# A change to a kernel

A Trainium2 kernel in Tile for eight cores. Each change is traced through the code before it is run; then its result is given, and at the end why.

## The inputs

From the reference program:

~~~python
D_MODEL = 1024
BATCH = 1
SEQ = 1024
DEPTH = 2
GRID_W = 64
EPS = 1e-6
ROPE_THETA = 10000.0
Q_BLOCK = 128
MLA_HEADS = 6
MLA_NOPE = 64
MLA_ROPE = 32
MLA_V = 64
MLA_QK = MLA_NOPE + MLA_ROPE
Q_LORA = 256
KV_LORA = 128
MLA_WIDTH = MLA_HEADS * MLA_V
NA_HEADS = 6
NA_DIM = 64
NA_WIDTH = NA_HEADS * NA_DIM
NA_KR_MAX = 8
NA_KC = 16
DIFF_HEADS = 4
DIFF_QK = 32
DIFF_V = 2 * DIFF_QK
DIFF_WIDTH = DIFF_HEADS * DIFF_V
MIX_WIDTH = MLA_WIDTH + NA_WIDTH + DIFF_WIDTH
IN_SIZES = (Q_LORA, KV_LORA, MLA_ROPE, 3 * NA_WIDTH, 3 * DIFF_WIDTH, MLA_WIDTH, NA_WIDTH, DIFF_WIDTH)
N_IN = sum(IN_SIZES)
IN_SPLITS = tuple(sum(IN_SIZES[:i + 1]) for i in range(len(IN_SIZES) - 1))
kernel_name = "hybrid_mla_natten_diff_encoder"
_drawn_inputs = setup_float32
def setup_float32(seed: int = 0) -> dict:
    key = jax.random.key(0)
    ks = jax.random.split(key, 24)
    f32 = jnp.float32
    L = DEPTH
    def nrm(k, shape, s):
        return jax.random.normal(k, shape, f32) * s
    def gain(k, shape):
        return 1.0 + 0.05 * jax.random.normal(k, shape, f32)
    return {
        "x": jax.random.normal(ks[0], (BATCH, SEQ, D_MODEL), f32),
        "c": jax.random.normal(ks[1], (BATCH, D_MODEL), f32),
        "ada_w": nrm(ks[2], (L, D_MODEL, 3 * D_MODEL), 0.5 * D_MODEL ** -0.5),
        "ada_b": nrm(ks[3], (L, 3 * D_MODEL), 0.02),
        "norm_g": gain(ks[4], (L, D_MODEL)),
        "w_in": nrm(ks[5], (L, D_MODEL, N_IN), D_MODEL ** -0.5),
        "q_lat_g": gain(ks[6], (L, Q_LORA)),
        "w_uq": nrm(ks[7], (L, Q_LORA, MLA_HEADS * MLA_QK), Q_LORA ** -0.5),
        "kv_lat_g": gain(ks[8], (L, KV_LORA)),
        "w_ukv": nrm(ks[9], (L, KV_LORA, MLA_HEADS * (MLA_NOPE + MLA_V)), KV_LORA ** -0.5),
        "mla_q_g": gain(ks[10], (L, MLA_QK)),
        "mla_k_g": gain(ks[11], (L, MLA_QK)),
        "na_q_g": gain(ks[12], (L, NA_DIM)),
        "na_k_g": gain(ks[13], (L, NA_DIM)),
        "na_rpb": nrm(ks[14], (L, NA_HEADS, 2 * NA_KR_MAX - 1, 2 * NA_KC - 1), 0.1),
        "diff_q_g": gain(ks[15], (L, DIFF_QK)),
        "diff_k_g": gain(ks[16], (L, DIFF_QK)),
        "lam_q1": nrm(ks[17], (L, DIFF_QK), 0.1),
        "lam_k1": nrm(ks[18], (L, DIFF_QK), 0.1),
        "lam_q2": nrm(ks[19], (L, DIFF_QK), 0.1),
        "lam_k2": nrm(ks[20], (L, DIFF_QK), 0.1),
        "subln_g": gain(ks[21], (L, DIFF_V)),
        "w_out": nrm(ks[22], (L, MIX_WIDTH, D_MODEL), MIX_WIDTH ** -0.5),
    }
def setup_float32(seed=0):
    import zlib
    import numpy as np
    out = dict(_drawn_inputs(seed))
    spreads = {}
    factors = {'ada_b': 4.734,
     'norm_g': 7.898,
     'q_lat_g': 8.0,
     'w_uq': 4.107,
     'kv_lat_g': 8.0,
     'mla_q_g': 8.0,
     'mla_k_g': 8.0,
     'na_q_g': 8.0,
     'na_k_g': 8.0,
     'na_rpb': 8.0,
     'diff_q_g': 8.0,
     'diff_k_g': 8.0,
     'lam_q1': 8.0,
     'lam_k1': 8.0,
     'lam_q2': 8.0,
     'lam_k2': 8.0,
     'subln_g': 8.0}
    for name, (base, spread) in spreads.items():
        noise = np.random.default_rng([zlib.crc32(name.encode()), seed]).standard_normal(out[name].shape)
        drawn = base * np.exp(spread * noise) if base else spread * noise
        out[name] = __import__('jax').numpy.asarray(drawn.astype(out[name].dtype))
    for name, factor in factors.items():
        out[name] = (out[name] * factor).astype(out[name].dtype)
    return out
def setup_inputs():
    return {k: jnp.asarray(v).astype(jnp.bfloat16) for k, v in setup_float32(0).items()}
~~~

## The kernel

This version passes the check below. Parts that the changes do not touch are left out, as marked.

~~~python
import math
import ml_dtypes
import numpy as np
import concourse.bass as bass
from concourse import mybir
from concourse.expressions import smax, smin
F32 = mybir.dt.float32
F16 = mybir.dt.float16
BF = mybir.dt.bfloat16
AF = mybir.ActivationFunctionType
ALU = mybir.AluOpType
AX = mybir.AxisListType
ET = mybir.EngineType
EPS = 1e-6
GROUP = [list(range(8))]
def input_shard_spec():
    a = ("core_a", "core_b", "hbm")
    return {"x": (None, a, None), "ada_w": (None, None, a), "ada_b": (None, a)}
def _mask_table():
    m = np.full((8, 128, 5, 128), -1e30, np.float32)
    p = np.arange(128)
    for c in range(8):
# ... lines 23 to 44 left out
    rope = np.concatenate([co, co, -si, si], axis=1).astype(np.float32)
# ... lines 46 to 52 left out
def kernel(tc, ins, outs):
    nc = tc.nc
    out = outs[0]
    V, A, G, PE, SP = nc.vector, nc.scalar, nc.gpsimd, nc.tensor, nc.sync
# ... lines 57 to 65 left out
    rp_d = [nc.dram_tensor(f"rpad{l}", [94, 127], BF) for l in range(2)]
    scr_d = nc.dram_tensor("scratch", [4, 8], F16)
    gn_d = nc.dram_tensor("gath_na", [8, 128, 1158], F16)
# ... lines 69 to 74 left out
    with st:
        cp = st.enter_context(tc.tile_pool(name="const", bufs=1))
        wk = st.enter_context(tc.tile_pool(name="work", bufs=1))
        gp = st.enter_context(tc.tile_pool(name="gath", bufs=1))
        ps = st.enter_context(tc.psum_pool(name="ps", bufs=1))
        st.enter_context(tc.manual_schedule(engines={ET.SP}))
        def pS(shape=(128, 512), dt=F32, name="pS"):
            return ps.tile(list(shape), dt, name=name, tag="s", bufs=3)
        def pT(shape=(128, 512), dt=F32, name="pT"):
            return ps.tile(list(shape), dt, name=name, tag="t", bufs=3)
        def small(shape, dt=F32, name="sm"):
            return ps.tile(list(shape), dt, name=name, tag="sm", bufs=2)
        def tl(shape, dt=F32, name="t", tag=None, bufs=1):
            return wk.tile(list(shape), dt, name=name, tag=tag or name, bufs=bufs)
        def bc(ap, shape):
            return ap.broadcast_to(list(shape))
        vrow = cp.tile([22, 128], BF, name="vrow")
        A.dma_start(vrow[0:8, :], ins["c"][0].rearrange("(k p) -> k p", p=128))
        identb = cp.tile([128, 128], BF, name="identb")
        SP.dma_start(identb[:], identb_d[:, :])
        A.dma_start(vrow[8:14, :], ins["ada_b"].rearrange("l (k p) -> (l k) p", p=128))
        x_tok = cp.tile([128, 1024], BF, name="x_tok")
        SP.dma_start(x_tok[:], ins["x"][0])
        A.dma_start(vrow[14:22, :], ins["norm_g"][0].rearrange("(k p) -> k p", p=128))
        def load_ada(l):
            t = tl([128, 8, 384], BF, name=f"ada{l}", tag="wD" if l == 0 else "bt")
            SP.dma_start(t[:], ins["ada_w"][l].rearrange("(k p) n -> p k n", p=128))
            return t
        ada = {0: load_ada(0)}
        sel = cp.tile([6, 384], F16, name="sel")
        SP.dma_start(sel[:], sel_d[:, :])
        ident16 = cp.tile([128, 128], F16, name="ident16")
        SP.dma_start(ident16[:], ident16_d[:, :])
        ident32 = cp.tile([128, 128], F32, name="ident32")
        SP.dma_start(ident32[:], ident_d[:, :])
        WG = {"A": (1824, 2336), "B": (0, 416), "C": (800, 1568), "D": (416, 800), "E": (1568, 1824), "F": (2336, 3360)}
        def load_w(l, g):
            a, b = WG[g]
            t = tl([128, 8, b - a], BF, name=f"w{g}{l}", tag=f"w{g}")
            src = ins["w_in"][l].rearrange("(k p) n -> p k n", p=128)[:, :, a:b]
            if b - a > 512:
                m = (b - a) // 2
                SP.dma_start(t[:, :, 0:m], src[:, :, 0:m])
                SP.dma_start(t[:, :, m:], src[:, :, m:])
            else:
                SP.dma_start(t[:], src)
            return t
        def load_wout(l):
            t = tl([128, 8, 1024], BF, name=f"wout{l}", tag="wF")
            src = ins["w_out"][l].rearrange("(k p) n -> p k n", p=128)
            SP.dma_start(t[:, 4:8], src[:, 4:8])
            SP.dma_start(t[:, 0:4], src[:, 0:4])
            return t
        def load_lat(l):
            ukv = tl([128, 768], BF, name=f"ukv{l}", tag="ukv")
            SP.dma_start(ukv[:], ins["w_ukv"][l])
            uq = tl([128, 2, 576], BF, name=f"uq{l}", tag="uq")
            SP.dma_start(uq[:], ins["w_uq"][l].rearrange("(k p) n -> p k n", p=128))
            return uq, ukv
        grow = tl([1, 2, 576], BF, name="grow", tag="r", bufs=2)
        go = {"mla_q_g": 0, "mla_k_g": 96, "na_q_g": 192, "na_k_g": 256, "diff_q_g": 320, "diff_k_g": 352, "subln_g": 384,
              "lam_q1": 448, "lam_k1": 480, "lam_q2": 512, "lam_k2": 544}
        rope = cp.tile([128, 64], F32, name="rope")
        G.dma_start(rope[:], rope_d[bass.ds(pid * 128, 128), :])
        for nm in ("diff_k_g", "mla_k_g", "diff_q_g", "mla_q_g", "na_k_g", "na_q_g"):
            n = ins[nm].shape[-1]
            G.dma_start(grow[0:1, :, go[nm]:go[nm] + n], ins[nm].rearrange("(a l) n -> a l n", a=1))
        W = {0: {}, 1: {}}
        ng = {}
        W[0]["A"] = load_w(0, "A")
        onesb = cp.tile([1, 128], BF, name="onesb")
        V.memset(onesb[:], 1.0)
        eps = cp.tile([128, 1], F32, name="eps")
# ... lines 148 to 150 left out
        vec = cp.tile([128, 22], F32, name="vec")
        V.tensor_copy(vec[:], pv_[:])
        sc = cp.tile([128, 8], F32, name="sc")
        sc2 = cp.tile([128, 8, 2], F16, name="sc2")
        A.activation(sc[:], vec[:, 0:8], AF.Exp, scale=-1.0)
        V.tensor_scalar(sc[:], sc[:], 1e30, 1.0, ALU.min, ALU.add)
        V.reciprocal(sc[:], sc[:])
        V.tensor_tensor(sc[:], sc[:], vec[:, 0:8], ALU.mult)
        V.tensor_copy(sc2[:, :, 0], sc[:])
        V.tensor_tensor(sc2[:, :, 1], sc[:], sc2[:, :, 0], ALU.subtract)
        modg = {}
        def mod_exchange(l):
            modg[l] = tl([6, 8, 128], F16, name=f"modg{l}", tag="modg")
            pm = small([128, 3, 2], name="pmod")
            for q in range(3):
                for k in range(8):
                    PE.matmul(pm[:, q, :], ada[l][:, k, q * 128:(q + 1) * 128], sc2[:, k, :], start=(k == 0), stop=(k == 7))
            mc = tl([128, 3], name="mc")
            V.tensor_tensor(mc[:], pm[:, :, 0], vec[:, 8 + 3 * l:11 + 3 * l], ALU.add)
            V.tensor_tensor(mc[:], mc[:], pm[:, :, 1], ALU.add)
            m2 = tl([128, 3, 2], F16, name="m2")
            V.tensor_copy(m2[:, :, 0], mc[:])
            V.tensor_tensor(m2[:, :, 1], mc[:], m2[:, :, 0], ALU.subtract)
            pmt = small([6, 128], F16, name="pmodT")
            PE.transpose(pmt[:], m2[:].rearrange("p q t -> p (q t)"), ident16[:])
            modr = tl([6, 128], F16, name="modr")
            V.tensor_copy(modr[:], pmt[:])
            with tc.collective(replica_groups=GROUP, shared_outs=[modg[l][:]], sems=1) as c_:
                inc = c_.remote_dma_broadcast_einops(modg[l][:], modr[:], remote_sem=c_.sems[0], repeat="R p f -> S p R f")
                c_.wait_inc(c_.sems[0], inc, acquire=[modg[l][:]])
        def mod_bc(dst, l, which, half):
            for i in range(4):
                r_, q = divmod(8 * which + 4 * half + i, 3)
                PE.matmul(dst[:, i * 128:(i + 1) * 128], sel[:, q * 128:(q + 1) * 128], modg[l][:, r_, :], start=True, stop=True)
        def rstd(ss, name, bias=None, newton=False):
            n = ss.shape[-1]
            r = tl([128, n], name=name, tag="rs", bufs=6)
            A.activation(r[:], ss, AF.Ln, bias=eps[:] if bias is None else bias)
            A.activation(r[:], r[:], AF.Exp, scale=-0.5)
            if newton:
                m = tl([128, n], name=name + "m", tag="rsm", bufs=4)
                a = tl([128, n], name=name + "a", tag="rsa", bufs=4)
                G.tensor_scalar(m[:], ss, EPS if bias is None else bias, 0.5, ALU.add, ALU.mult)
                G.tensor_tensor(a[:], r[:], r[:], ALU.mult)
                G.tensor_tensor(a[:], a[:], m[:], ALU.mult)
                G.tensor_scalar(a[:], a[:], -1.0, 1.5, ALU.mult, ALU.add)
                G.tensor_tensor(r[:], r[:], a[:], ALU.mult)
            return r
        def w4(name):
            return tl([128, 1024], name=name, tag="w4", bufs=2)
        mod_exchange(0)
        SP.dma_start(scr_d[0:1, 0:1], modg[0][0:1, 0, 0:1])
        junk = tl([128, 1024], BF, name="junk", tag="hlT")
        xss = tl([128, 1], name="xss")
        A.activation(junk[:], x_tok[:], AF.Square, scale=1.0 / 32, accum_out=xss[:])
        xr = rstd(xss[:], "xr", newton=True)
        xn = w4("xn")
        xnT = tl([128, 1024], name="xnT", tag="x1")
        for a in range(2):
            s_ = slice(a * 512, (a + 1) * 512)
            V.tensor_scalar(xn[:, s_], x_tok[:, s_], xr[:], None, ALU.mult)
            pt = pS(name="pxT")
            for k in range(4):
                c0 = a * 512 + k * 128
                PE.transpose(pt[:, k * 128:(k + 1) * 128], xn[:, c0:c0 + 128], ident32[:])
            (A.copy if a else V.tensor_copy)(xnT[:, s_], pt[:])
        W[0]["E"] = load_w(0, "E")
        rt_ = {}
        for l in range(2):
            rt_[l] = cp.tile([94, 31], BF, name=f"rpt{l}")
            V.memset(rt_[l][:], 0.0)
            SP.dma_start(rt_[l][2:92, :], ins["na_rpb"][l].rearrange("h d u -> (h d) u"))
        W[0]["B"] = load_w(0, "B")
        latg = cp.tile([128, 2, 384], BF, name="latg")
        def load_latg(l):
            SP.dma_start(latg[:, l, 256:384], ins["kv_lat_g"][l:l + 1, :].broadcast_to([128, 128]))
            SP.dma_start(latg[:, l, 0:256], ins["q_lat_g"][l:l + 1, :].broadcast_to([128, 256]))
        load_latg(0)
        W[0]["uq"], W[0]["ukv"] = load_lat(0)
        W[0]["C"] = load_w(0, "C")
        W[0]["D"] = load_w(0, "D")
        ada[1] = load_ada(1)
        mask = cp.tile([128, 640], BF, name="mask")
        G.dma_start(mask[:], mask_d[bass.ds(pid, 1), :, :].rearrange("a p n -> (a p) n"))
        for nm in ("subln_g", "lam_q1", "lam_k1", "lam_q2", "lam_k2"):
            n = ins[nm].shape[-1]
            G.dma_start(grow[0:1, :, go[nm]:go[nm] + n], ins[nm].rearrange("(a l) n -> a l n", a=1))
        flip = cp.tile([128, 128], BF, name="flip")
        SP.dma_start(flip[:], flip_d[:, :])
        seln = cp.tile([128, 768], F16, name="seln")
        SP.dma_start(seln[:], seln_d[:, :])
        mt = cp.tile([128, 8, 98], F16, name="mt")
        G.memset(mt[:], 0.0)
        mTn = [cp.tile([128, 128], F16, name=f"mTn{i}") for i in range(2)]
        for t in mTn:
            G.memset(t[:], 0.0)
        gb, RT, neglam, lam_init = [], [], [], []
        for l in range(2):
            g_ = cp.tile([128, 576], BF, name=f"gb{l}")
            for a, b in ((0, 512), (512, 576)):
                pg = pT(name="pg")
                PE.matmul(pg[:, 0:b - a], onesb[:], grow[0:1, l, a:b], start=True, stop=True)
                A.copy(g_[:, a:b], pg[:, 0:b - a])
            gb.append(g_)
            rt = {}
            for nm, o in (("dk", 352), ("dq", 320), ("mk", 160), ("mq", 64)):
                c_ = cp.tile([128, 64], F32, name=f"rt_{nm}{l}")
                G.tensor_tensor(c_[:, 0:32], g_[:, o:o + 32], rope[:, 0:32], ALU.mult)
                G.tensor_tensor(c_[:, 32:48], g_[:, o + 16:o + 32], rope[:, 32:48], ALU.mult)
                G.tensor_tensor(c_[:, 48:64], g_[:, o:o + 16], rope[:, 48:64], ALU.mult)
                rt[nm] = c_
            RT.append(rt)
            lv = cp.tile([128, 64], F32, name=f"lv{l}")
            ls = cp.tile([128, 2], F32, name=f"ls{l}")
            G.tensor_tensor(lv[:, 0:32], g_[:, 448:480], g_[:, 480:512], ALU.mult)
            G.tensor_tensor(lv[:, 32:64], g_[:, 512:544], g_[:, 544:576], ALU.mult)
            V.tensor_reduce(ls[:], lv[:].rearrange("p (a n) -> p a n", a=2), AX.X, ALU.add)
            A.activation(ls[:], ls[:], AF.Exp)
            nl = cp.tile([128, 1], F32, name=f"nl{l}")
            li = 0.8 - 0.6 * math.exp(-0.3 * l)
            V.tensor_tensor(nl[:], ls[:, 1:2], ls[:, 0:1], ALU.subtract)
            V.tensor_scalar(nl[:], nl[:], -li, None, ALU.add)
            neglam.append(nl)
            lam_init.append(li)
        gd = gp.tile([128, 8, 1284], F16, name="gd")
        gm = gp.tile([128, 8, 1926], F16, name="gm")
        sd = gp.tile([128, 1284], F16, name="sd")
        sm_ = gp.tile([128, 1926], F16, name="sm_")
        sn = gp.tile([128, 1158], F16, name="sn")
# ... lines 280 to 283 left out
        G.memset(sm_[96:128, 0:1536], 64.0)
        for v_ in (sd_v, sm_v, sn_v):
            G.memset(v_[:, :, 64:65], 1.0)
        for l in range(2):
            rp_ = tl([94, 127], BF, name=f"rpp{l}")
            V.memset(rp_[:], 0.0)
            V.tensor_scalar(rp_[:, 48:79], rt_[l][:, ::-1], 8.0, None, ALU.mult)
            SP.dma_start(rp_d[l][:, :], rp_[:])
        def bias_table(l):
            bt = tl([128, 5, 6, 128], BF, name=f"bt{l}", tag="bt")
            for j in range(5):
                for kr in range(2):
                    for qr in range(2):
                        base = rp_d[l][bass.ds(dr0 + (2 * j + kr - qr), 1), :]
                        src = bass.AP(base.tensor, base.offset, [[1, 64], [15 * 127, 6], [1, 64]])
                        SP.dma_start(bt[kr * 64:(kr + 1) * 64, j, :, qr * 64:(qr + 1) * 64], src)
            for j in range(5):
                G.tensor_tensor(bt[:, j, :, :], bt[:, j, :, :],
                                bc(mask[:, j * 128:(j + 1) * 128].unsqueeze(1), [128, 6, 128]), ALU.add)
            return bt
        BT = {}
        def hT_pair(l):
            hhT = tl([128, 1024], F16, name=f"hhT{l}", tag="hhT")
            hlT = tl([128, 1024], F16, name=f"hlT{l}", tag="hlT") if l == 0 else None
            return hhT, hlT
        pmc = small([128, 24], name="pmc")
        for r_ in range(8):
            PE.matmul(pmc[:, 3 * r_:3 * r_ + 3], modg[0][:, r_, :], sel[:, ::128], start=True, stop=True)
        A0 = tl([128, 8], name="A0")
        B0 = tl([128, 8], name="B0")
        V.scalar_tensor_tensor(A0[:], pmc[:, 8:16], 1.0, vec[:, 14:22], ALU.add, ALU.mult)
        V.tensor_copy(B0[:], pmc[:, 0:8])
        hT0 = hT_pair(0)
        h32 = w4("h32")
        for k in range(8):
            c_ = slice(k * 128, (k + 1) * 128)
            (G if k % 4 == 3 else V).tensor_scalar(h32[:, c_], xnT[:, c_], A0[:, k:k + 1], B0[:, k:k + 1], ALU.mult, ALU.add)
            A.activation(hT0[0][:, c_], xnT[:, c_], AF.Identity, bias=B0[:, k:k + 1], scale=A0[:, k:k + 1])
            if k % 4 == 3:
                s_ = slice((k - 3) * 128, (k + 1) * 128)
                V.tensor_tensor(hT0[1][:, s_], h32[:, s_], hT0[0][:, s_], ALU.subtract)
        def layer(l, hT):
            w = W[l]
            two = l == 0
            hh, hl = hT
            g_ = gb[l]
            def proj(dst, wt, a, b, lo):
                lo = lo if two else 0
                for k in range(8):
                    PE.matmul(dst, hh[:, k * 128:(k + 1) * 128], wt[:, k, a:b], start=(k == 0), stop=(k == 7 and not lo))
                if lo:
                    for k in range(8):
                        PE.matmul(dst[:, 0:lo], hl[:, k * 128:(k + 1) * 128], wt[:, k, a:a + lo], start=False, stop=(k == 7))
            def sums(srcs, H, d, n, name):
                sq = tl([128, H, d], name="sq" + name, tag="sq")
                o = 0
                for s_ in srcs:
                    k = s_.shape[1]
                    A.activation(sq[:, o:o + k], s_, AF.Square, scale=n ** -0.5)
                    o += k
                ss = tl([128, H], name="ss" + name, tag="ss", bufs=4)
                V.tensor_reduce(ss[:], sq[:], AX.X, ALU.add)
                return ss
            def rope_raw(dst, src, tab, H, name, eng=V):
                u = tl([128, H, 32], name="ru" + name, tag="ru", bufs=2)
                v4 = src.rearrange("p h (a e) -> p h a e", a=2)
                eng.tensor_tensor(u[:].rearrange("p h (a e) -> p h a e", a=2), v4[:, :, ::-1, :],
                                bc(tab[:, 32:64].rearrange("p (a e) -> p a e", a=2).unsqueeze(1), [128, H, 2, 16]), ALU.mult)
                eng.tensor_tensor(dst, src, bc(tab[:, 0:32].unsqueeze(1), [128, H, 32]), ALU.mult)
                eng.tensor_tensor(dst, dst, u[:], ALU.add)
            def scaled(r, rs, H, d, hi, lo, eng):
                rb = bc(rs[:].unsqueeze(2), [128, H, d])
                if not two:
                    eng.tensor_tensor(hi, r, rb, ALU.mult)
                    return
                t = tl([128, H, d], name="tsc", tag="tsc", bufs=2)
                eng.tensor_tensor(t[:], r, rb, ALU.mult)
                A.copy(hi, t[:])
                eng.tensor_tensor(lo, t[:], hi, ALU.subtract)
            def transposes(dst, src_of, n, rows, eng):
                pt = small([128, 1024], F16, name="ptr")
                for i in range(n):
                    PE.transpose(pt[0:rows, i * 128:(i + 1) * 128], src_of(i), ident16[:])
                eng(dst, pt[0:rows, 0:n * 128])
# ... lines 368 to 371 left out
            kd = pa[:, 0:256].rearrange("p (u d) -> p u d", d=32)
            ss = sums([kd], 8, 32, 32, "dk")
            r = tl([128, 8, 32], name="rdk", tag="r", bufs=2)
            rope_raw(r[:], kd, RT[l]["dk"], 8, "dk")
            rs = rstd(ss[:], "rsdk", newton=two)
            pav = pT(name="pdv")
            proj(pav[:, 0:256], w["A"], 256, 512, 0)
            A.copy(sd_v[:, :, 0:64], pav[:, 0:256].rearrange("p (h e) -> p h e", e=64))
            if two:
                kst = tl([128, 8, 96], F16, name="kst", tag="hx", bufs=3)
                scaled(r[:], rs, 8, 32, kst[:, :, 0:32], kst[:, :, 32:64], V)
                G.tensor_copy(kst[:, :, 64:96], kst[:, :, 0:32])
                transposes(sd[0:96, 0:1024], lambda i: kst[:, i, :], 8, 96, V.tensor_copy)
# ... lines 385 to 397 left out
            qd = pq[:, 0:256].rearrange("p (u d) -> p u d", d=32)
            ss = sums([qd], 8, 32, 32, "dq")
            qc = tl([128, 8, 32], name="qc", tag="qc")
            A.copy(qc[:], qd)
            r = tl([128, 8, 32], name="rdq", tag="r", bufs=2)
            rope_raw(r[:], qc[:], RT[l]["dq"], 8, "dq", G)
            rs = rstd(ss[:], "rsdq", newton=two)
            qst = tl([128, 8, 96], F16, name="qst", tag="hx", bufs=3)
            if two:
                scaled(r[:], rs, 8, 32, qst[:, :, 0:32], qst[:, :, 64:96], G)
                G.tensor_copy(qst[:, :, 32:64], qst[:, :, 0:32])
            else:
# ... lines 410 to 414 left out
            transposes(qdT[0:96].rearrange("p u t -> p (u t)"), lambda i: qst[:, i, :], 8, 96, A.copy)
            pb = pT(name="plat")
            proj(pb[:, 0:416], w["B"], 0, 416, 416)
            sql = tl([128, 416], name="sql", tag="sq")
            ssl = tl([128, 3], name="ssl", bufs=2)
            A.activation(sql[:, 0:256], pb[:, 0:256], AF.Square, scale=1.0 / 16, accum_out=ssl[:, 0:1])
            A.activation(sql[:, 256:384], pb[:, 256:384], AF.Square, scale=128 ** -0.5, accum_out=ssl[:, 1:2])
            A.activation(sql[:, 384:416], pb[:, 384:416], AF.Square, scale=96 ** -0.5, accum_out=ssl[:, 2:3])
            rl_ = rstd(ssl[:, 0:2], "rslat", newton=two)
            lat = tl([128, 384], F32 if two else F16, name=f"lat{l}", tag="tsc", bufs=2)
            for i, (a, b) in enumerate(((256, 384), (0, 256))):
                V.scalar_tensor_tensor(lat[:, a:b], pb[:, a:b], rl_[:, 1 - i:2 - i], latg[:, l, a:b], ALU.mult, ALU.mult)
            kr = tl([128, 1, 32], name="kr")
            rope_raw(kr[:], pb[:, 384:416].rearrange("p (h e) -> p h e", h=1), RT[l]["mk"], 1, "mk")
            kb = tl([128, 1], name="kb")
            V.tensor_scalar(kb[:], ssl[:, 2:3], EPS, None, ALU.add)
            if two:
                lat2 = tl([128, 2, 384], F16, name="lat2", tag="hx", bufs=3)
# ... lines 433 to 445 left out
            kv = [p_[:, 0:384].rearrange("p (h e) -> p h e", e=128) for p_ in pk]
            ss = sums([v_[:, :, 0:64] for v_ in kv], 6, 64, 96, "mk")
            r = tl([128, 6, 96], name="rmk", tag="r", bufs=2)
            for i in range(2):
                h3 = slice(3 * i, 3 * i + 3)
                V.tensor_tensor(r[:, h3, 0:64], kv[i][:, :, 0:64], bc(g_[:, 96:160].unsqueeze(1), [128, 3, 64]), ALU.mult)
                A.copy(sm_v[:, h3, 0:64], kv[i][:, :, 64:128])
            G.tensor_copy(r[:, :, 64:96], bc(kr[:], [128, 6, 32]))
            rs = rstd(ss[:], "rsmk", bias=kb[:], newton=two)
            kh = tl([128, 6, 96], F16, name="kh", tag="hx", bufs=3)
            kl = tl([128, 6, 96], F16, name="kl", tag="hx2", bufs=2) if two else None
            scaled(r[:], rs, 6, 96, kh[:], kl[:] if two else None, V)
            if two:
                transposes(sm_[0:96, 0:768], lambda i: kh[:, i, :], 6, 96, A.copy)
                transposes(sm_[0:96, 768:1536], lambda i: kl[:, i, :], 6, 96, V.tensor_copy)
                cc.remote_dma_broadcast_einops(gm[:], sm_[:], remote_sem=cc.sems[1], repeat="R p f -> S p R f")
            else:
                transposes(sm_[0:96, 768:1536], lambda i: kh[:, i, :], 6, 96, V.tensor_copy)
# ... lines 464 to 467 left out
            proj(pnv[:, 0:384], w["C"], 384, 768, 0)
            A.copy(sn_v[:, :, 0:64], pnv[:, 0:384].rearrange("p (h e) -> p h e", e=64))
            def na_head(p_, o, name, hi, lo, eng):
                src = p_[:, 0:384].rearrange("p (h e) -> p h e", e=64)
                ss = sums([src], 6, 64, 64, name)
                r = tl([128, 6, 64], name="r" + name, tag="r", bufs=2)
                V.tensor_tensor(r[:], src, bc(g_[:, o:o + 64].unsqueeze(1), [128, 6, 64]), ALU.mult)
                rs = rstd(ss[:], "rs" + name, newton=two)
                scaled(r[:], rs, 6, 64, hi, lo, eng)
            nk = tl([128, 6, 128], F16, name="nk", tag="hx", bufs=3)
            na_head(pn, 256, "nk", nk[:, :, 0:64], nk[:, :, 64:128], V)
            if two:
                transposes(sn[:, 0:768], lambda i: nk[:, i, :], 6, 128, A.copy)
            else:
                G.memset(sn[64:128, 0:768], 64.0)
                transposes(sn[0:64, 0:768], lambda i: nk[:, i, 0:64], 6, 64, A.copy)
            cc.remote_dma_broadcast_einops(gn_d[:, :, :], sn[:], remote_sem=cc.sems[2], repeat="R p f -> S R p f")
            cc.wait_inc(cc.sems[0], 16, acquire=[gd[:]])
            cc.wait_inc(cc.sems[1], 16, acquire=[gm[:]])
            cc.wait_inc(cc.sems[2], 16, acquire=[gn_d[:, :, :]])
            coll.__exit__(None, None, None)
            if two:
                BT[0] = bias_table(0)
                W[0]["F"] = load_w(0, "F")
            kna = tl([128, 5, 1158], F16, name=f"kna{l}", tag="wC")
            SP.dma_start(kna[:], gn_d[bass.ds(p0, 5), :, :].rearrange("j p f -> p j f"))
            pu = [pS(name="pu0"), pT(name="pu1")]
            for i in range(2):
                n = 0
                for o in ((0, 384) if two else (0,)):
# ... lines 498 to 504 left out
            for i in range(2):
                A.copy(qc[:, 3 * i:3 * i + 3], qm[i])
            r = tl([128, 6, 96], name="rmq", tag="r", bufs=2)
            G.tensor_tensor(r[:, :, 0:64], qc[:, :, 0:64], bc(g_[:, 0:64].unsqueeze(1), [128, 6, 64]), ALU.mult)
            rope_raw(r[:, :, 64:96], qc[:, :, 64:96], RT[l]["mq"], 6, "mq", G)
            rs = rstd(ss[:], "rsmq", newton=two)
            qh = tl([128, 6, 96], F16, name="qh", tag="hx", bufs=3)
            ql = tl([128, 6, 96], F16, name="ql", tag="hx2", bufs=2) if two else None
            scaled(r[:], rs, 6, 96, qh[:], ql[:] if two else None, G)
            qhT = tl([128, 6, 128], F16, name="qhT", tag="qhT")
            transposes(qhT[0:96].rearrange("p u t -> p (u t)"), lambda i: qh[:, i, :], 6, 96, A.copy)
            if two:
                qlT = tl([128, 6, 128], F16, name="qlT", tag="qlT")
# ... lines 518 to 530 left out
            else:
                G.memset(q1[:, :, 64:96], 0.0)
                na_head(pnq, 192, "nq", q1[:, :, 0:64], None, V)
                transposes(q1T[0:96].rearrange("p u t -> p (u t)"), lambda i: q1[:, i, 0:96], 6, 96, A.copy)
            gs, gt = w4("gs"), w4("gt")
            sg = tl([128, 1024], F16, name="sg")
            for a in range(2):
                s_ = slice(a * 512, (a + 1) * 512)
                pg = (pS, pT)[a](name="pgate")
                proj(pg[:], w["F"], a * 512, (a + 1) * 512, 0)
                A.copy(gs[:, s_], pg[:])
                G.tensor_scalar(gs[:, s_], gs[:, s_], -60.0, 0.0, ALU.max, ALU.add)
                A.activation(gt[:, s_], gs[:, s_], AF.Exp, scale=-1.0)
                A.activation(gt[:, s_], gt[:, s_], AF.Ln, bias=1.0)
                A.activation(gt[:, s_], gt[:, s_], AF.Exp, scale=-1.0)
            G.tensor_tensor(sg[:, 0:768], gt[:, 0:768], gs[:, 0:768], ALU.mult)
            G.tensor_scalar(gs[:, 768:1024], gs[:, 768:1024], 1.0 - lam_init[l], 0.0, ALU.mult, ALU.add)
            for h in range(4):
                c_ = slice(768 + 64 * h, 832 + 64 * h)
                G.tensor_tensor(gs[:, c_], gs[:, c_], g_[:, 384:448], ALU.mult)
            G.tensor_tensor(sg[:, 768:1024], gt[:, 768:1024], gs[:, 768:1024], ALU.mult)
            wo = load_wout(l)
            if two:
                load_latg(1)
                ng[1] = tl([128, 1024], BF, name="ng1", tag="ng")
                SP.dma_start(ng[1][:], ins["norm_g"][1:2, :].broadcast_to([128, 1024]))
                for g in "AB":
                    W[1][g] = load_w(1, g)
                W[1]["uq"], W[1]["ukv"] = load_lat(1)
                W[1]["E"] = load_w(1, "E")
            gbc = tl([128, 1024], name="gbc")
            for a in range(2):
                p_ = pT(name="pgb")
                mod_bc(p_, l, 2, a)
                A.copy(gbc[:, a * 512:(a + 1) * 512], p_[:])
            AB = None
            if two:
                W[1]["D"] = load_w(1, "D")
                mod_exchange(1)
                AB = w4("A2"), w4("B2")
                for a in range(2):
                    s_ = slice(a * 512, (a + 1) * 512)
                    psc, psh = pT(name="psc"), pT(name="psh")
                    mod_bc(psc, 1, 1, a)
                    mod_bc(psh, 1, 0, a)
                    V.scalar_tensor_tensor(AB[0][:, s_], psc[:], 1.0, ng[1][:, s_], ALU.add, ALU.mult)
                    A.copy(AB[1][:, s_], psh[:])
            ocat = tl([128, 1024], F16, name="ocat", tag="hk")
            oT = tl([128, 1024], F16, name="oT", tag="hlT")
            bt = BT[l]
            mxs = {}
            def S(kind, u):
                if kind not in mxs:
                    mxs[kind] = tl([128, 8, 2], name="mx" + kind, tag="mx", bufs=3)
                mx = mxs[kind]
# ... lines 586 to 629 left out
            def P_of(pt_, n, scale):
                P = tl([128, 512], F16, name="P", tag="P", bufs=4)
                A.activation(P[:, 0:n], pt_[:, 0:n], AF.Exp, scale=scale)
                return P
            def ST(kind, u, pv):
                if kind == "n":
                    for j0, j1 in ((0, 3), (3, 5)):
# ... lines 637 to 649 left out
                        P = P_of(s_, n, 0.125)
# ... lines 651 to 653 left out
                for a in range(2):
# ... lines 655 to 669 left out
                    P = P_of(s_, 512, (32 if kind == "d" else 96) ** -0.5)
                    for i in range(4):
                        j = a * 4 + i
                        v_ = gd[:, j, 1024 + (u // 2) * 65:1089 + (u // 2) * 65] if kind == "d" else gm[:, j, 1536 + u * 65:1601 + u * 65]
                        PE.matmul(pv, P[:, i * 128:(i + 1) * 128], v_, start=(j == 0), stop=(j == 7))
            def out_T(k0, n, eng):
                pt = small([128, 512], F16, name="pto")
                for i in range(n):
                    PE.transpose(pt[:, i * 128:(i + 1) * 128], ocat[:, (k0 + i) * 128:(k0 + i + 1) * 128], ident16[:])
                eng(oT[:, k0 * 128:(k0 + n) * 128], pt[:, 0:n * 128])
            def fin_d(pv, hp):
                rl = tl([128, 4], name="rl", bufs=2)
                V.reciprocal(rl[:], pv[:, :, 64])
                rn = tl([128, 2], name="rn", bufs=2)
                V.tensor_scalar(rn[:], rl[:, 1::2], neglam[l][:], None, ALU.mult)
                o1 = tl([128, 2, 64], name="o1", bufs=2)
                o2 = tl([128, 2, 64], name="o2", bufs=2)
                V.tensor_tensor(o1[:], pv[:, 0::2, 0:64], bc(rl[:, 0::2].unsqueeze(2), [128, 2, 64]), ALU.mult)
                V.tensor_tensor(o2[:], pv[:, 1::2, 0:64], bc(rn[:].unsqueeze(2), [128, 2, 64]), ALU.mult)
                G.tensor_tensor(o1[:], o1[:], o2[:], ALU.add)
                sso = tl([128, 2], name="sso", bufs=2)
                for i in range(2):
                    A.activation(o2[:, i], o1[:, i], AF.Square, scale=0.125, accum_out=sso[:, i:i + 1])
                rs = rstd(sso[:], "rsod")
                for i in range(2):
                    c_ = slice(768 + (2 * hp + i) * 64, 832 + (2 * hp + i) * 64)
                    V.scalar_tensor_tensor(ocat[:, c_], o1[:, i], rs[:, i:i + 1], sg[:, c_], ALU.mult, ALU.mult)
                out_T(6 + hp, 1, A.copy)
            def fin_h(pv, u, o):
                rl = tl([128, 1], name="rlh", bufs=3)
                V.reciprocal(rl[:], pv[:, 64:65])
                c_ = slice(o + u * 64, o + u * 64 + 64)
                V.scalar_tensor_tensor(ocat[:, c_], pv[:, 0:64], rl[:], sg[:, c_], ALU.mult, ALU.mult)
            groups = [("d", 0, 4), ("d", 4, 4), ("m", 0, 3), ("m", 3, 3), ("n", 0, 3), ("n", 3, 3)]
            def stage1(i):
                kind, u0, n = groups[i]
                for u in range(u0, u0 + n):
                    S(kind, u)
                mrows(kind, u0, n, 4 * (i % 2))
            def stage2(i):
                kind, u0, n = groups[i]
                pv = small([128, n, 65], name="pv" + kind)
                for u in range(u0, u0 + n):
                    ST(kind, u, pv[:, u - u0, :])
                    if kind != "d":
                        fin_h(pv[:, u - u0, :], u, 384 if kind == "n" else 0)
                if kind == "d":
                    fin_d(pv, u0 // 4)
            stage1(0)
            for i in range(1, 6):
                stage1(i)
                stage2(i - 1)
            out_T(0, 3, A.copy)
            stage2(5)
            out_T(3, 3, V.tensor_copy)
            if two:
                W[1]["C"] = load_w(1, "C")
                BT[1] = bias_table(1)
            py = [pS(name="py0"), pS(name="py1")]
# ... lines 729 to 734 left out
        py, gbc, (A2, B2) = layer(0, hT0)
# ... lines 736 to 758 left out
        py, gbc, _ = layer(1, hT1)
# ... lines 760 to 766 left out
        with tc.collective(replica_groups=GROUP, shared_outs=[gm[:]], sems=1) as c_:
            inc = c_.remote_dma_broadcast_einops(fin, xo[:], remote_sem=c_.sems[0], repeat="R p f -> S p R f")
            c_.wait_inc(c_.sems[0], inc, acquire=[gm[:]])
        SP.dma_start(out[0].rearrange("(r p) f -> p r f", r=8), fin)
~~~

## The check

Each version is built for the chip and then run in the instruction-level simulator with its race detector on. The run must end, and the outputs must be finite and agree with the reference within bounds. A version can fail by a data race, a semaphore race, a deadlock, NaN or inf, wrong values, a read of memory that it has not written, or a refusal by the build. The simulator fills memory that was never written with NaN and refuses most reads of bytes that still belong to an earlier tile. Tile gives a tile its slot at its first write; tiles of one tag take their slots in the order in which the code first writes them, while other ready work may be reordered; a deadlock over slots is found when the kernel is built. The race detector takes semaphore waits and drains, with what follows from them, as order. Queue order serves between TensorE's matmuls and transposes, except in the row-tile case below; on another engine it does not order a compute instruction's write after an earlier compute instruction's read, whatever the distance. It also counts as data races, when nothing orders them, two engines on one PSUM bank and 32-partition quadrant, reads included; two matmuls from different row tiles of one tiling mode into one bank and quadrant; and two Pool instructions in which different Q7 cores both read or both write the same 16 partitions, the cores being counted from each operand's start partition. A wait on an engine's compute instruction covers its earlier compute instructions. Most reads of SBUF or PSUM bytes last written under another tensor's name are refused, padding included.

## Change 1, to the kernel above

~~~diff
--- before.py
+++ after.py
@@ -97,7 +97,7 @@
         SP.dma_start(x_tok[:], ins["x"][0])
         A.dma_start(vrow[14:22, :], ins["norm_g"][0].rearrange("(k p) -> k p", p=128))
         def load_ada(l):
-            t = tl([128, 8, 384], BF, name=f"ada{l}", tag="wD" if l == 0 else "bt")
+            t = tl([128, 8, 384], BF, name=f"ada{l}", tag="wD" if l == 0 else "wA")
             SP.dma_start(t[:], ins["ada_w"][l].rearrange("(k p) n -> p k n", p=128))
             return t
         ada = {0: load_ada(0)}
@@ -159,8 +159,7 @@
         V.tensor_copy(sc2[:, :, 0], sc[:])
         V.tensor_tensor(sc2[:, :, 1], sc[:], sc2[:, :, 0], ALU.subtract)
         modg = {}
-        def mod_exchange(l):
-            modg[l] = tl([6, 8, 128], F16, name=f"modg{l}", tag="modg")
+        def mod_vec(l):
             pm = small([128, 3, 2], name="pmod")
             for q in range(3):
                 for k in range(8):
@@ -175,6 +174,9 @@
             PE.transpose(pmt[:], m2[:].rearrange("p q t -> p (q t)"), ident16[:])
             modr = tl([6, 128], F16, name="modr")
             V.tensor_copy(modr[:], pmt[:])
+            return modr
+        def mod_send(l, modr):
+            modg[l] = tl([6, 8, 128], F16, name=f"modg{l}", tag="modg")
             with tc.collective(replica_groups=GROUP, shared_outs=[modg[l][:]], sems=1) as c_:
                 inc = c_.remote_dma_broadcast_einops(modg[l][:], modr[:], remote_sem=c_.sems[0], repeat="R p f -> S p R f")
                 c_.wait_inc(c_.sems[0], inc, acquire=[modg[l][:]])
@@ -182,28 +184,20 @@
             for i in range(4):
                 r_, q = divmod(8 * which + 4 * half + i, 3)
                 PE.matmul(dst[:, i * 128:(i + 1) * 128], sel[:, q * 128:(q + 1) * 128], modg[l][:, r_, :], start=True, stop=True)
-        def rstd(ss, name, bias=None, newton=False):
+        def rstd(ss, name, bias=None):
             n = ss.shape[-1]
             r = tl([128, n], name=name, tag="rs", bufs=6)
             A.activation(r[:], ss, AF.Ln, bias=eps[:] if bias is None else bias)
             A.activation(r[:], r[:], AF.Exp, scale=-0.5)
-            if newton:
-                m = tl([128, n], name=name + "m", tag="rsm", bufs=4)
-                a = tl([128, n], name=name + "a", tag="rsa", bufs=4)
-                G.tensor_scalar(m[:], ss, EPS if bias is None else bias, 0.5, ALU.add, ALU.mult)
-                G.tensor_tensor(a[:], r[:], r[:], ALU.mult)
-                G.tensor_tensor(a[:], a[:], m[:], ALU.mult)
-                G.tensor_scalar(a[:], a[:], -1.0, 1.5, ALU.mult, ALU.add)
-                G.tensor_tensor(r[:], r[:], a[:], ALU.mult)
             return r
         def w4(name):
             return tl([128, 1024], name=name, tag="w4", bufs=2)
-        mod_exchange(0)
+        mod_send(0, mod_vec(0))
         SP.dma_start(scr_d[0:1, 0:1], modg[0][0:1, 0, 0:1])
         junk = tl([128, 1024], BF, name="junk", tag="hlT")
         xss = tl([128, 1], name="xss")
         A.activation(junk[:], x_tok[:], AF.Square, scale=1.0 / 32, accum_out=xss[:])
-        xr = rstd(xss[:], "xr", newton=True)
+        xr = rstd(xss[:], "xr")
         xn = w4("xn")
         xnT = tl([128, 1024], name="xnT", tag="x1")
         for a in range(2):
@@ -214,6 +208,43 @@
                 c0 = a * 512 + k * 128
                 PE.transpose(pt[:, k * 128:(k + 1) * 128], xn[:, c0:c0 + 128], ident32[:])
             (A.copy if a else V.tensor_copy)(xnT[:, s_], pt[:])
+        gb, RT, neglam = {}, {}, {}
+        lam_init = [0.8 - 0.6 * math.exp(-0.3 * l) for l in range(2)]
+        def gains(l):
+            g_ = cp.tile([128, 576], BF, name=f"gb{l}")
+            pg = small([128, 512], name="pg")
+            PE.matmul(pg[:, 0:384], onesb[:], grow[0:1, l, 0:384], start=True, stop=True)
+            (V.tensor_copy if l == 0 else A.copy)(g_[:, 0:384], pg[:, 0:384])
+            gb[l] = g_
+            RT[l] = {}
+        def table(l, nm, eng):
+            o = {"dk": 352, "dq": 320, "mk": 160, "mq": 64}[nm]
+            g_ = gb[l]
+            c_ = cp.tile([128, 64], F32, name=f"rt_{nm}{l}")
+            eng.tensor_tensor(c_[:, 0:32], g_[:, o:o + 32], rope[:, 0:32], ALU.mult)
+            eng.tensor_tensor(c_[:, 32:48], g_[:, o + 16:o + 32], rope[:, 32:48], ALU.mult)
+            eng.tensor_tensor(c_[:, 48:64], g_[:, o:o + 16], rope[:, 48:64], ALU.mult)
+            RT[l][nm] = c_
+        def lam(l):
+            g_ = gb[l]
+            pg = small([128, 512], name="pg")
+            PE.matmul(pg[:, 0:192], onesb[:], grow[0:1, l, 384:576], start=True, stop=True)
+            A.copy(g_[:, 384:576], pg[:, 0:192])
+            lv = cp.tile([128, 64], F32, name=f"lv{l}")
+            ls = cp.tile([128, 2], F32, name=f"ls{l}")
+            G.tensor_tensor(lv[:, 0:32], g_[:, 448:480], g_[:, 480:512], ALU.mult)
+            G.tensor_tensor(lv[:, 32:64], g_[:, 512:544], g_[:, 544:576], ALU.mult)
+            V.tensor_reduce(ls[:], lv[:].rearrange("p (a n) -> p a n", a=2), AX.X, ALU.add)
+            A.activation(ls[:], ls[:], AF.Exp)
+            nl = cp.tile([128, 1], F32, name=f"nl{l}")
+            V.tensor_tensor(nl[:], ls[:, 1:2], ls[:, 0:1], ALU.subtract)
+            V.tensor_scalar(nl[:], nl[:], -lam_init[l], None, ALU.add)
+            neglam[l] = nl
+        gains(0)
+        table(0, "dk", V)
+        table(0, "mk", G)
+        table(0, "dq", G)
+        table(0, "mq", G)
         W[0]["E"] = load_w(0, "E")
         rt_ = {}
         for l in range(2):
@@ -229,7 +260,7 @@
         W[0]["uq"], W[0]["ukv"] = load_lat(0)
         W[0]["C"] = load_w(0, "C")
         W[0]["D"] = load_w(0, "D")
-        ada[1] = load_ada(1)
+        W[0]["F"] = load_w(0, "F")
         mask = cp.tile([128, 640], BF, name="mask")
         G.dma_start(mask[:], mask_d[bass.ds(pid, 1), :, :].rearrange("a p n -> (a p) n"))
         for nm in ("subln_g", "lam_q1", "lam_k1", "lam_q2", "lam_k2"):
@@ -244,34 +275,6 @@
         mTn = [cp.tile([128, 128], F16, name=f"mTn{i}") for i in range(2)]
         for t in mTn:
             G.memset(t[:], 0.0)
-        gb, RT, neglam, lam_init = [], [], [], []
-        for l in range(2):
-            g_ = cp.tile([128, 576], BF, name=f"gb{l}")
-            for a, b in ((0, 512), (512, 576)):
-                pg = pT(name="pg")
-                PE.matmul(pg[:, 0:b - a], onesb[:], grow[0:1, l, a:b], start=True, stop=True)
-                A.copy(g_[:, a:b], pg[:, 0:b - a])
-            gb.append(g_)
-            rt = {}
-            for nm, o in (("dk", 352), ("dq", 320), ("mk", 160), ("mq", 64)):
-                c_ = cp.tile([128, 64], F32, name=f"rt_{nm}{l}")
-                G.tensor_tensor(c_[:, 0:32], g_[:, o:o + 32], rope[:, 0:32], ALU.mult)
-                G.tensor_tensor(c_[:, 32:48], g_[:, o + 16:o + 32], rope[:, 32:48], ALU.mult)
-                G.tensor_tensor(c_[:, 48:64], g_[:, o:o + 16], rope[:, 48:64], ALU.mult)
-                rt[nm] = c_
-            RT.append(rt)
-            lv = cp.tile([128, 64], F32, name=f"lv{l}")
-            ls = cp.tile([128, 2], F32, name=f"ls{l}")
-            G.tensor_tensor(lv[:, 0:32], g_[:, 448:480], g_[:, 480:512], ALU.mult)
-            G.tensor_tensor(lv[:, 32:64], g_[:, 512:544], g_[:, 544:576], ALU.mult)
-            V.tensor_reduce(ls[:], lv[:].rearrange("p (a n) -> p a n", a=2), AX.X, ALU.add)
-            A.activation(ls[:], ls[:], AF.Exp)
-            nl = cp.tile([128, 1], F32, name=f"nl{l}")
-            li = 0.8 - 0.6 * math.exp(-0.3 * l)
-            V.tensor_tensor(nl[:], ls[:, 1:2], ls[:, 0:1], ALU.subtract)
-            V.tensor_scalar(nl[:], nl[:], -li, None, ALU.add)
-            neglam.append(nl)
-            lam_init.append(li)
         gd = gp.tile([128, 8, 1284], F16, name="gd")
         gm = gp.tile([128, 8, 1926], F16, name="gm")
         sd = gp.tile([128, 1284], F16, name="sd")
@@ -284,10 +287,10 @@
         G.memset(sm_[96:128, 0:1536], 64.0)
         for v_ in (sd_v, sm_v, sn_v):
             G.memset(v_[:, :, 64:65], 1.0)
-        for l in range(2):
+        def bias_rows(l):
             rp_ = tl([94, 127], BF, name=f"rpp{l}")
-            V.memset(rp_[:], 0.0)
-            V.tensor_scalar(rp_[:, 48:79], rt_[l][:, ::-1], 8.0, None, ALU.mult)
+            G.memset(rp_[:], 0.0)
+            G.tensor_scalar(rp_[:, 48:79], rt_[l][:, ::-1], 8.0, 0.0, ALU.mult, ALU.add)
             SP.dma_start(rp_d[l][:, :], rp_[:])
         def bias_table(l):
             bt = tl([128, 5, 6, 128], BF, name=f"bt{l}", tag="bt")
@@ -315,13 +318,15 @@
         V.tensor_copy(B0[:], pmc[:, 0:8])
         hT0 = hT_pair(0)
         h32 = w4("h32")
-        for k in range(8):
-            c_ = slice(k * 128, (k + 1) * 128)
-            (G if k % 4 == 3 else V).tensor_scalar(h32[:, c_], xnT[:, c_], A0[:, k:k + 1], B0[:, k:k + 1], ALU.mult, ALU.add)
-            A.activation(hT0[0][:, c_], xnT[:, c_], AF.Identity, bias=B0[:, k:k + 1], scale=A0[:, k:k + 1])
-            if k % 4 == 3:
-                s_ = slice((k - 3) * 128, (k + 1) * 128)
-                V.tensor_tensor(hT0[1][:, s_], h32[:, s_], hT0[0][:, s_], ALU.subtract)
+        for a in range(2):
+            for k in range(4 * a, 4 * a + 4):
+                c_ = slice(k * 128, (k + 1) * 128)
+                V.tensor_scalar(h32[:, c_], xnT[:, c_], A0[:, k:k + 1], B0[:, k:k + 1], ALU.mult, ALU.add)
+                if k % 2:
+                    c2 = slice((k - 1) * 128, (k + 1) * 128)
+                    A.copy(hT0[0][:, c2], h32[:, c2])
+            s_ = slice(a * 512, (a + 1) * 512)
+            (G if a else V).tensor_tensor(hT0[1][:, s_], h32[:, s_], hT0[0][:, s_], ALU.subtract)
         def layer(l, hT):
             w = W[l]
             two = l == 0
@@ -373,7 +378,7 @@
             ss = sums([kd], 8, 32, 32, "dk")
             r = tl([128, 8, 32], name="rdk", tag="r", bufs=2)
             rope_raw(r[:], kd, RT[l]["dk"], 8, "dk")
-            rs = rstd(ss[:], "rsdk", newton=two)
+            rs = rstd(ss[:], "rsdk")
             pav = pT(name="pdv")
             proj(pav[:, 0:256], w["A"], 256, 512, 0)
             A.copy(sd_v[:, :, 0:64], pav[:, 0:256].rearrange("p (h e) -> p h e", e=64))
@@ -401,7 +406,7 @@
             A.copy(qc[:], qd)
             r = tl([128, 8, 32], name="rdq", tag="r", bufs=2)
             rope_raw(r[:], qc[:], RT[l]["dq"], 8, "dq", G)
-            rs = rstd(ss[:], "rsdq", newton=two)
+            rs = rstd(ss[:], "rsdq")
             qst = tl([128, 8, 96], F16, name="qst", tag="hx", bufs=3)
             if two:
                 scaled(r[:], rs, 8, 32, qst[:, :, 0:32], qst[:, :, 64:96], G)
@@ -420,7 +425,7 @@
             A.activation(sql[:, 0:256], pb[:, 0:256], AF.Square, scale=1.0 / 16, accum_out=ssl[:, 0:1])
             A.activation(sql[:, 256:384], pb[:, 256:384], AF.Square, scale=128 ** -0.5, accum_out=ssl[:, 1:2])
             A.activation(sql[:, 384:416], pb[:, 384:416], AF.Square, scale=96 ** -0.5, accum_out=ssl[:, 2:3])
-            rl_ = rstd(ssl[:, 0:2], "rslat", newton=two)
+            rl_ = rstd(ssl[:, 0:2], "rslat")
             lat = tl([128, 384], F32 if two else F16, name=f"lat{l}", tag="tsc", bufs=2)
             for i, (a, b) in enumerate(((256, 384), (0, 256))):
                 V.scalar_tensor_tensor(lat[:, a:b], pb[:, a:b], rl_[:, 1 - i:2 - i], latg[:, l, a:b], ALU.mult, ALU.mult)
@@ -451,7 +456,7 @@
                 V.tensor_tensor(r[:, h3, 0:64], kv[i][:, :, 0:64], bc(g_[:, 96:160].unsqueeze(1), [128, 3, 64]), ALU.mult)
                 A.copy(sm_v[:, h3, 0:64], kv[i][:, :, 64:128])
             G.tensor_copy(r[:, :, 64:96], bc(kr[:], [128, 6, 32]))
-            rs = rstd(ss[:], "rsmk", bias=kb[:], newton=two)
+            rs = rstd(ss[:], "rsmk", bias=kb[:])
             kh = tl([128, 6, 96], F16, name="kh", tag="hx", bufs=3)
             kl = tl([128, 6, 96], F16, name="kl", tag="hx2", bufs=2) if two else None
             scaled(r[:], rs, 6, 96, kh[:], kl[:] if two else None, V)
@@ -472,7 +477,7 @@
                 ss = sums([src], 6, 64, 64, name)
                 r = tl([128, 6, 64], name="r" + name, tag="r", bufs=2)
                 V.tensor_tensor(r[:], src, bc(g_[:, o:o + 64].unsqueeze(1), [128, 6, 64]), ALU.mult)
-                rs = rstd(ss[:], "rs" + name, newton=two)
+                rs = rstd(ss[:], "rs" + name)
                 scaled(r[:], rs, 6, 64, hi, lo, eng)
             nk = tl([128, 6, 128], F16, name="nk", tag="hx", bufs=3)
             na_head(pn, 256, "nk", nk[:, :, 0:64], nk[:, :, 64:128], V)
@@ -487,10 +492,18 @@
             cc.wait_inc(cc.sems[2], 16, acquire=[gn_d[:, :, :]])
             coll.__exit__(None, None, None)
             if two:
+                SP.dma_start(scr_d[1:2, 0:1], gm[0:1, 7, 0:1])
+                ada[1] = load_ada(1)
+                for i in range(2):
+                    bias_rows(i)
                 BT[0] = bias_table(0)
-                W[0]["F"] = load_w(0, "F")
             kna = tl([128, 5, 1158], F16, name=f"kna{l}", tag="wC")
             SP.dma_start(kna[:], gn_d[bass.ds(p0, 5), :, :].rearrange("j p f -> p j f"))
+            gbc = tl([128, 1024], name="gbc")
+            for a in range(2):
+                p_ = pT(name="pgb")
+                mod_bc(p_, l, 2, a)
+                A.copy(gbc[:, a * 512:(a + 1) * 512], p_[:])
             pu = [pS(name="pu0"), pT(name="pu1")]
             for i in range(2):
                 n = 0
@@ -507,7 +520,7 @@
             r = tl([128, 6, 96], name="rmq", tag="r", bufs=2)
             G.tensor_tensor(r[:, :, 0:64], qc[:, :, 0:64], bc(g_[:, 0:64].unsqueeze(1), [128, 6, 64]), ALU.mult)
             rope_raw(r[:, :, 64:96], qc[:, :, 64:96], RT[l]["mq"], 6, "mq", G)
-            rs = rstd(ss[:], "rsmq", newton=two)
+            rs = rstd(ss[:], "rsmq")
             qh = tl([128, 6, 96], F16, name="qh", tag="hx", bufs=3)
             ql = tl([128, 6, 96], F16, name="ql", tag="hx2", bufs=2) if two else None
             scaled(r[:], rs, 6, 96, qh[:], ql[:] if two else None, G)
@@ -532,6 +545,8 @@
                 G.memset(q1[:, :, 64:96], 0.0)
                 na_head(pnq, 192, "nq", q1[:, :, 0:64], None, V)
                 transposes(q1T[0:96].rearrange("p u t -> p (u t)"), lambda i: q1[:, i, 0:96], 6, 96, A.copy)
+            if two:
+                lam(0)
             gs, gt = w4("gs"), w4("gt")
             sg = tl([128, 1024], F16, name="sg")
             for a in range(2):
@@ -550,7 +565,10 @@
                 G.tensor_tensor(gs[:, c_], gs[:, c_], g_[:, 384:448], ALU.mult)
             G.tensor_tensor(sg[:, 768:1024], gt[:, 768:1024], gs[:, 768:1024], ALU.mult)
             wo = load_wout(l)
-            if two:
+            def next_mod():
+                if not two:
+                    return None
+                mv = mod_vec(1)
                 load_latg(1)
                 ng[1] = tl([128, 1024], BF, name="ng1", tag="ng")
                 SP.dma_start(ng[1][:], ins["norm_g"][1:2, :].broadcast_to([128, 1024]))
@@ -558,15 +576,12 @@
                     W[1][g] = load_w(1, g)
                 W[1]["uq"], W[1]["ukv"] = load_lat(1)
                 W[1]["E"] = load_w(1, "E")
-            gbc = tl([128, 1024], name="gbc")
-            for a in range(2):
-                p_ = pT(name="pgb")
-                mod_bc(p_, l, 2, a)
-                A.copy(gbc[:, a * 512:(a + 1) * 512], p_[:])
-            AB = None
-            if two:
                 W[1]["D"] = load_w(1, "D")
-                mod_exchange(1)
+                mod_send(1, mv)
+                gains(1)
+                for nm in ("dk", "dq", "mk", "mq"):
+                    table(1, nm, G)
+                lam(1)
                 AB = w4("A2"), w4("B2")
                 for a in range(2):
                     s_ = slice(a * 512, (a + 1) * 512)
@@ -575,6 +590,7 @@
                     mod_bc(psh, 1, 0, a)
                     V.scalar_tensor_tensor(AB[0][:, s_], psc[:], 1.0, ng[1][:, s_], ALU.add, ALU.mult)
                     A.copy(AB[1][:, s_], psh[:])
+                return AB
             ocat = tl([128, 1024], F16, name="ocat", tag="hk")
             oT = tl([128, 1024], F16, name="oT", tag="hlT")
             bt = BT[l]
@@ -717,6 +733,8 @@
                     fin_d(pv, u0 // 4)
             stage1(0)
             for i in range(1, 6):
+                if i == 2:
+                    AB = next_mod()
                 stage1(i)
                 stage2(i - 1)
             out_T(0, 3, A.copy)
~~~

### Trace

1. Hunks in order.
 - `load_ada(1)` moves from tag `bt` to tag `wA` and is called after `coll.__exit__` in layer 0.
 - `mod_exchange` splits into `mod_vec` (tag `sm`, `mc`, `m2`, `modr`) and `mod_send` (`modg`).
 - `rstd` loses Newton, with tags `rsm` and `rsa`.
 - `gains`, `table` and `lam` replace the gain loop; `pg` moves from `t` to `sm`.
 - `W[0]["F"]` loads early.
 - `bias_rows` runs on Pool, late.
 - `hT0[0]` is copied from `h32`, and half of the low part is formed on Pool.
 - In `layer`: a `scr_d[1:2, 0:1]` store from `gm`, `gbc` moved up, `lam(0)` before the gates, and `next_mod` called at `i == 2`.

2. Tag `wA`, one slot. The first writes in code order are wA0, ada1, wA1. wA0 is 8*512*2 = 8192 bytes and ada1 is 8*384*2 = 6144, so the slot does not grow. ada1's DMA waits for the last reader of wA0, `proj(pav[:, 0:256], w["A"], 256, 512, 0)`, which comes before `coll.__exit__`. wA1 is loaded in `next_mod` after `mv = mod_vec(1)`, whose 24 matmuls are the only readers of ada1. No cycle here.

3. Tag `bt` now holds bt0, then bt1. bt0 no longer waits for any ada1 reader, so an earlier dependency disappears. bt1 waits for layer 0's `n` heads, which all come earlier in code.

4. SP runs in code order. Can it block on work that needs a later SP load? Its order is scr_d, ada1, two rpp stores, bt0, kna, wout0, latg(1), ng1, wA1, wB1, ukv/uq, wE1, wD1. wout0 waits for the gate projections, which read wF0; that was loaded before the layer. wA1 waits for `pm`. `pm` needs an `sm` slot after the first `pvd` and its `pto`. Those need gd, the diff scores, `neglam[0]` and `sg`, and none of these comes from a later SP load in the printed lines. So `pm` proceeds and SP does too. mrows is left out and no claim is made for it.

5. Tag `r`, two slots, is the suspicious place: `grow = tl([1, 2, 576], BF, name="grow", tag="r", bufs=2)`. Its last reader was before the layers; it is now `lam(1)` inside layer 0's attention, via `grow[0:1, l, 384:576]`. So grow holds one slot through rdk, rdq, rmk, rnk, rmq and the q-side `na_head`. Does layer 0 need two more at once? rdk's last reader is `scaled(r[:], rs, 8, 32, kst...)`, before rdq's first write. rdq ends at its `scaled`, before rmk; rmk ends at `scaled(...kh...)`, before `na_head(pn, ...)`; rnk ends within `na_head`; rmq ends at `scaled(...qh...)`. Each is released without needing the next. One slot from the free pool is therefore enough: the cost is overlap, not a cycle. grow is 2*576*2 = 2304 bytes, and so is a [6, 96] F32 tile, so the slot does not grow.

6. Columns of grow. `gains` reads 0:384. The first G loop writes mla_q 0:96, mla_k 96:192, na_q 192:256, na_k 256:320, diff_q 320:352, diff_k 352:384, for both layers. `lam` reads 384:576: subln 384:448 and four vectors of 32 from 448, all written by the second G loop. Both loops precede the reads. The two matmul widths are 384 and 192, each within a 2 KiB bank.

7. Readers of gb. Before `lam(0)`, layer 0 reads only columns below 384: 96:160, 256:320, 192:256, 0:64. `g_[:, 384:448]` is read in the gate block, after `lam(0)`. `gains(1)`, four tables and `lam(1)` all run before layer 1. `neglam` becomes a dictionary and is indexed by `l`; `lam_init` is a two-entry list.

8. `modg`, one slot. modg0 is read by the `scr_d` store, `pmc` and `mod_bc(p_, 0, 2, a)`. That last read is now before `pu`, hence before `mod_send(1)`. modg1 is a `shared_outs` of its collective, so the slot is taken after those readers. In layer 1, `mod_bc(p_, 1, 2, a)` follows the acquire in layer 0. gbc has one slot: layer 1's write follows the layer 0 residual in code and waits for its readers.

9. PSUM. At `next_mod`, stage1(1) and stage2(0) have been issued and no printed `sm` tile remains open. `pm`, `pmodT` and two `pg` tiles pass one after another through two slots. psc and psh take two of three `t` slots. In `pm` each q group closes (k = 0..7) before the next opens, so clearing the bank's bits does no harm: finished groups keep their data, as the Trainium skill's PSUM page states that only bits are cleared. Reads of one `pg` come from a single engine, A or V.

10. Pool operands. `G.tensor_scalar(rp_[:, 48:79], rt_[l][:, ::-1], 8.0, 0.0, ALU.mult, ALU.add)` has SBUF operands starting at partition 0, and two scalar ops like every other Pool use. The step is -1 inside one partition: 31 elements ending at the row start, in bounds. The memset covers the rest of the 127 columns before the store. `(G if a else V).tensor_tensor(hT0[1]...)` reads h32 and hT0[0], both SBUF. All Pool starts are partition 0, so the same core serves the same 16 partitions. table(1) reads SBUF only.

11. rp_d order. Store and bias reads are both SP DMAs, and the Trainium skill's DMA page says one queue does not order a read after a write. The store used to be far ahead; now bt0's reads follow directly. Is there a wait? rp_d is a tensor known to Tile, and the hand-built source uses `base.tensor`, so its access history gives the read-after-write edge and a semaphore wait. It rests on that tracking, not on distance.

12. h32 and hT0. For a = 0: k = 0, 1 write h32 0:256, then A copies them; k = 2, 3 do 256:512; then V subtracts 0:512. For a = 1 the same covers 512:1024 and Pool subtracts. Every column is written before it is read, and the low part still complements the rounded high part.

13. Accuracy without Newton. The ScalarE page gives exp an error up to 165 ULP, about 1e-5 to 2e-5 relative. A logit reaches at most about 64*sqrt(96) = 627, so the shift is near 0.01 at the extreme. Layer 1 already ran without Newton and in plain F16, whose rounding of 5e-4 is far coarser. Wrong values are unlikely.

14. The small store: scr_d is [4, 8] F16, so row 1 is in bounds. `gm[0:1, 7, 0:1]` follows `cc.wait_inc(cc.sems[1], 16, acquire=[gm[:]])`. w4: A2 and B2 still follow gs and gt, whose readers end at `sg`. `AB` is bound at i == 2, to None in layer 1.

15. Forecast: no certain fault emerges. The riskiest accesses are the late grow reads, closed by the sequential lives of the `r` tiles, and the close rp_d store and read, closed by the tracked dependency. A pass is expected, with residual doubt over a slot deadlock or a DRAM race.

Verdict before the run: it passes the check (chance of passing: 77 in 100).

### Result

The version passed the check.

## Why change 1 passed

A near version read memory that it had not written, or went out of bounds:

~~~text
concourse.bass_interp.WorkerFailure: Worker process crashed during simulation: 1 (exit code 1), 2 (exit code 1), 3 (exit code 1), 4 (exit code 1), 5 (exit code 1), 6 (exit code 1), 8 (exit code 1)
Worker 1 raised RuntimeError: Attempt to read data for sbuf tensor grow_132 (id: 13) accessed memory that's partially uninitialized
(The other workers' errors are in this exception's `raised`, and on stderr.)
~~~

From that version to this one (the hunks that bear on the fault; 3 others are left out):

~~~diff
--- before.py
+++ after.py
@@ -213,8 +213,7 @@
         def gains(l):
             g_ = cp.tile([128, 576], BF, name=f"gb{l}")
-            for a, b in ((0, 448), (448, 576)):
-                pg = small([128, 512], name="pg")
-                PE.matmul(pg[:, 0:b - a], onesb[:], grow[0:1, l, a:b], start=True, stop=True)
-                (V.tensor_copy if l == 0 else A.copy)(g_[:, a:b], pg[:, 0:b - a])
+            pg = small([128, 512], name="pg")
+            PE.matmul(pg[:, 0:384], onesb[:], grow[0:1, l, 0:384], start=True, stop=True)
+            (V.tensor_copy if l == 0 else A.copy)(g_[:, 0:384], pg[:, 0:384])
             gb[l] = g_
             RT[l] = {}
@@ -229,4 +228,7 @@
         def lam(l):
             g_ = gb[l]
+            pg = small([128, 512], name="pg")
+            PE.matmul(pg[:, 0:192], onesb[:], grow[0:1, l, 384:576], start=True, stop=True)
+            A.copy(g_[:, 384:576], pg[:, 0:192])
             lv = cp.tile([128, 64], F32, name=f"lv{l}")
             ls = cp.tile([128, 2], F32, name=f"ls{l}")
@@ -544,4 +546,6 @@
                 na_head(pnq, 192, "nq", q1[:, :, 0:64], None, V)
                 transposes(q1T[0:96].rearrange("p u t -> p (u t)"), lambda i: q1[:, i, 0:96], 6, 96, A.copy)
+            if two:
+                lam(0)
             gs, gt = w4("gs"), w4("gt")
             sg = tl([128, 1024], F16, name="sg")
~~~

The place most likely to break is `grow`, because `gains(0)` now runs before the second Pool loop has filled it. When `gains(0)` runs, only the first loop (`"diff_k_g", "mla_k_g", "diff_q_g", "mla_q_g", "na_k_g", "na_q_g"`) has written, and by the offsets in `go` that covers columns 0 to 383. The line that keeps it right is `PE.matmul(pg[:, 0:384], onesb[:], grow[0:1, l, 0:384], start=True, stop=True)`. Columns 384:576 hold `subln_g` and the four `lam_` vectors. They are read in `lam`, whose first call stands after the second loop and before `g_[:, 384:448]` is used.

The near version split the row as `((0, 448), (448, 576))` inside `gains`. Its first matmul took 384 written columns and 64 unwritten ones. That fits "grow_132 (id: 13) accessed memory that's partially uninitialized"; the message names the tensor, not the instruction, so which of the two matmuls in `gains` raised it is likely rather than stated. In the kernel before the change the whole row was read only after both loops.

The deciding rule comes from the check and the message: most reads of SBUF bytes not yet written are refused, a matmul's read of `grow` among them.

The trace in hindsight. The forecast was right, and step 6 decided it: `gains` stops at 384, the first loop fills 0:384, and `lam` follows the second loop. Its sentence "Both loops precede the reads" is false as worded: `gains(0)` stands before the second loop, and only its stop at column 384 makes that harmless.

Step 10 is false as worded: "All Pool starts are partition 0". `G.memset(sm_[96:128, 0:1536], 64.0)` starts at 96 and `G.memset(sn[64:128, 0:768], 64.0)` at 64; the Pool instructions that the change adds do all start at 0.

Step 8 rests on left-out lines for the residual that reads `gbc`, step 4 for `mrows`, and step 11 on assumed tracking through the hand-built pattern.

The pass settles the slot doubt over `r` and the `rp_d` doubt for the build and simulator. It also settles accuracy without Newton within the check's bounds; no run on a chip is shown.

To carry over. When a read of a tile filled in parts by several DMAs is moved earlier, list which columns each earlier load has written and compare them with the exact range the moved instruction reads.
